# A change to a kernel

A Trainium2 kernel in Tile. Each change is traced through the code before it is run; then its result is given, and at the end why.

## The inputs

From the reference program:

~~~python
D_MODEL = 1024
BATCH = 1
SEQ = 512
DEPTH = 1
GRID_W = 64
HEAD_DIM = 64
NA_HEADS = 8
NA_KH_MAX = 8
NA_KW = 16
NA_QBLK = 16
NA_BAND = 2 * NA_KW
NA_W = NA_HEADS * HEAD_DIM
GQA_HEADS = 8
GQA_KV_HEADS = 2
GQA_QBLK = 128
ROPE_THETA = 10000.0
GQA_Q_W = GQA_HEADS * HEAD_DIM
GQA_KV_W = GQA_KV_HEADS * HEAD_DIM
MEM_TOKENS = 256
MEM_HEADS = 4
MEM_HEAD_DIM = 128
MEM_W = MEM_HEADS * MEM_HEAD_DIM
N_BRANCH = 3
BRANCH_WIDTH = 512
GATE_W = N_BRANCH * D_MODEL
IN_W = 3 * NA_W + GQA_Q_W + 2 * GQA_KV_W + MEM_W + GATE_W
N_EXPERTS = 16
EC_CAPACITY_FACTOR = 2
D_FF_EXPERT = 1024
LN_EPS = 1e-5
RMS_EPS = 1e-6
DN_ALPHA = (2 * DEPTH) ** 0.25
DN_BETA = (8 * DEPTH) ** -0.25
NEG_INF = -1e30
kernel_name = "hybrid_natten_gqa_mem_ec_moe_deepnorm"
_drawn_inputs = setup_inputs
def setup_inputs(seed: int = 0) -> dict:
    key = jax.random.key(seed)
    ks = jax.random.split(key, 20)
    def nrm(k, shape, scale):
        return jax.random.normal(k, shape, jnp.float32) * scale
    return {
        "x": nrm(ks[0], (BATCH, SEQ, D_MODEL), 1.0),
        "mem": nrm(ks[1], (BATCH, MEM_TOKENS, D_MODEL), 1.0),
        "w_in": nrm(ks[2], (DEPTH, D_MODEL, IN_W), D_MODEL ** -0.5),
        "b_gate": nrm(ks[3], (DEPTH, GATE_W), 0.1),
        "na_rpb": nrm(ks[4], (DEPTH, NA_HEADS, 2 * NA_KH_MAX - 1, 2 * NA_KW - 1), 0.05),
        "gqa_q_gain": 1.0 + nrm(ks[5], (DEPTH, HEAD_DIM), 0.1),
        "gqa_k_gain": 1.0 + nrm(ks[6], (DEPTH, HEAD_DIM), 0.1),
        "w_mem_kv": nrm(ks[7], (DEPTH, D_MODEL, 2 * MEM_W), D_MODEL ** -0.5),
        "w_branch": nrm(ks[8], (DEPTH, N_BRANCH, BRANCH_WIDTH, D_MODEL), BRANCH_WIDTH ** -0.5),
        "w_out": nrm(ks[9], (DEPTH, D_MODEL, D_MODEL), D_MODEL ** -0.5 * DN_BETA),
        "ln1_g": 1.0 + nrm(ks[10], (DEPTH, D_MODEL), 0.1),
        "ln1_b": nrm(ks[11], (DEPTH, D_MODEL), 0.02),
        "w_router": nrm(ks[12], (DEPTH, D_MODEL, N_EXPERTS), D_MODEL ** -0.5),
        "w_gate_up": nrm(ks[13], (DEPTH, N_EXPERTS, D_MODEL, 2 * D_FF_EXPERT), D_MODEL ** -0.5),
        "w_down": nrm(ks[14], (DEPTH, N_EXPERTS, D_FF_EXPERT, D_MODEL), D_FF_EXPERT ** -0.5 * DN_BETA),
        "ln2_g": 1.0 + nrm(ks[15], (DEPTH, D_MODEL), 0.1),
        "ln2_b": nrm(ks[16], (DEPTH, D_MODEL), 0.02),
    }
def setup_inputs(seed=0):
    import zlib
    import numpy as np
    out = dict(_drawn_inputs(seed))
    spreads = {}
    factors = {'b_gate': 8.0,
     'na_rpb': 26.693,
     'gqa_q_gain': 8.0,
     'gqa_k_gain': 8.0,
     'ln1_b': 2.799,
     'ln2_b': 2.869}
    for name, (base, spread) in spreads.items():
        noise = np.random.default_rng([zlib.crc32(name.encode()), seed]).standard_normal(out[name].shape)
        drawn = base * np.exp(spread * noise) if base else spread * noise
        out[name] = __import__('jax').numpy.asarray(drawn.astype(out[name].dtype))
    for name, factor in factors.items():
        out[name] = (out[name] * factor).astype(out[name].dtype)
    return out
~~~

## The kernel

This version passes the check below. Parts that the changes do not touch are left out, as marked.

~~~python
import math
from contextlib import ExitStack
import concourse.bass as bass
import concourse.tile as tile
from concourse import mybir
from concourse.masks import make_identity
from concourse._compat import with_exitstack
F32 = mybir.dt.float32
F32R = mybir.dt.float32r
F16 = mybir.dt.float16
I32 = mybir.dt.int32
AF = mybir.ActivationFunctionType
ALU = mybir.AluOpType
AX = mybir.AxisListType
PSUM = bass.MemoryType.PSUM
P = 128
D = 1024
S = 512
KD = 8
NT = 4
NEXP = 16
CAP = 64
DN_ALPHA = 2.0 ** 0.25
LN_EPS = 1e-5
RMS_EPS = 1e-6
# ... lines 26 to 32 stand in the diff
LAST_ROWS = "bf"
# ... lines 34 to 40 stand in the diff
N_SINGLE = 51
N_PAIR = N_SINGLE + len(RING) - len(ONCE)
# ... lines 43 to 49 stand in the diff
    order = []
    for e in range(NEXP):
        lead = {NEXP - 2: 3, NEXP - 1: 1}.get(e, 4)
        order += [("gu", e, k) for k in range(lead)]
        if e:
            order += [("dn", e - 1, k) for k in range(4)]
        order += [("gu", e, k) for k in range(lead, KD)]
    return order + [("dn", NEXP - 1, k) for k in range(4)]
def expert_loads():
    order = expert_order()
    leave = {t: order.index(("gu", e, 0)) for t, e in LEAVE.items()}
    free, loads, tag, i = list(RING), [], [], 0
    for n in range(len(order)):
        while free and i < len(order):
            most = [w for a, w in WIDTHS if i >= a][-1]
            group = [g for g in (QUADS if i >= N_PAIR else PAIRS) if free[0] in g]
# ... lines 66 to 73 left out
            loads.append((i, tags))
# ... lines 75 to 78 left out
        if t not in ONCE and not (t in LEAVE and n >= leave[t]):
            free.append(t)
# ... lines 81 to 83 left out
def layer_kernel(ctx: ExitStack, tc: tile.TileContext, xt, xn, first0, wu, bgate, rpb, gains, wrt,
# ... lines 85 to 94 left out
    mp = mixers.enter_context(tc.tile_pool(name="mp", bufs=1, reuse_waits="tile"))
    ps = ctx.enter_context(tc.tile_pool(name="ps", bufs=1, space=PSUM))
    ctx.enter_context(tc.manual_schedule())
    def R(tag, shape, name, dt=F32, bufs=None):
        return (rp if tag in STAY else mp).tile(shape, dt, name=name, tag=tag, bufs=bufs)
    for t in PLACES:
        for q in PAIRED.get(t, (t,)):
            R(q, [P, 1024 if t in PAIRED else 2048], f"place{q}")
# ... lines 103 to 114 left out
    def RH(tag, name, dt=F32R):
        return Halves(*(R(tag + c, [P, 4, S], name + c, dt) for c in "ab"))
    turn = {"S": 0, "T": 0}
# ... lines 118 to 126 left out
    def hi_lo(hi, lo, src):
        nc.scalar.copy(hi, src)
        nc.vector.tensor_tensor(lo, src, hi.bitcast(F32), op=ALU.subtract)
# ... lines 130 to 141 left out
            twins[tag] = [R(tag, [P, 2, 1024], f"{tag}_twin", dt), 0]
        t = twins[tag]
        t[1] += 1
        return t[0][:, (t[1] - 1) % 2]
    def hi_tile(i):
        return R(("hi", "hiB", "hi3")[i % 3], [P, 1024], f"whi{i}", F32R)
    class Stream:
        AHEAD_DMA = 2
        def __init__(self):
            self.nd = 0
            self.ns = 0
# ... lines 153 to 166 stand in the diff
            else:
                t = twin("raw")
            nc.sync.dma_start(t, wu[i])
            self.raw[i] = t
            self.nd += 1
            for f in after.pop(i, ()):
                f()
        def _split(self):
            i = self.ns
            if i >= self.nd:
                self._dma()
            raw = self.raw.pop(i)
            if i in HOMES:
                both = R(HOMES[i], [P, 2, 1024], f"whl{i}", F32R)
                hi, lo = both[:, 0], both[:, 1]
            else:
                hi = hi_tile(i)
                lo = lo_tile(i)
            hi_lo(hi, lo, raw)
            self.hl[i] = (hi, lo)
            self.ns += 1
        def prefetch(self, n=2):
            while self.ns < min(self.stop, self.used + n):
# ... lines 190 to 196 stand in the diff
                self._split()
            r = [self.hl.pop(self.used + j) for j in range(n)]
            self.used += n
            return r
    def lo_tile(i):
        if i % 3 == 2:
            return R("lo2", [P, 1024], f"wlo{i}", F32R)
        return twin("lo", F32R)
    after = {}
    ws = Stream()
    fr = [R(t, [P, 2, 768], f"first{j}") for j, t in enumerate(("A2", "Ma"))]
    fh = [R(t, [P, 2, 768], f"firsth{j}", F32R) for j, t in enumerate(("A3", "E0"))]
    fl = [R(t, [P, 2, 768], f"firstl{j}", F32R) for j, t in enumerate(("A4", "Mb"))]
# ... lines 210 to 218 left out
    xh = RH("G0", "xh")
    xl = RH("G1", "xl")
    xr = [R("A0", [P, 4, S], "xr0"), R("A1", [P, 4, S], "xr1")]
    def load_x(c):
        nc.sync.dma_start(xr[c // 2][:, 2 * (c % 2):2 * (c % 2) + 2], xt[:, 2 * c:2 * c + 2])
    for i in range(4):
        nc.sync.dma_start(fr[i // 2][:, i % 2], first0[:, i])
    ws.nd = 1
    for _ in range(5):
        ws._dma()
    for c in range(4):
        load_x(c)
        ws._dma()
    for i in range(4):
        hi_lo(fh[i // 2][:, i % 2], fl[i // 2][:, i % 2], fr[i // 2][:, i % 2])
    ws.hl[0] = None
    ws.ns = 1
    def split_x(c):
        hi_lo(xh[:, 2 * c:2 * c + 2], xl[:, 2 * c:2 * c + 2], xr[c // 2][:, 2 * (c % 2):2 * (c % 2) + 2])
# ... lines 238 to 251 left out
    bg_t = consts[:, 480:504]
    nc.sync.dma_start(bg_t, bgate)
    nc.gpsimd.tensor_scalar(bg_t, bg_t, 0.5, None, op0=ALU.mult)
# ... lines 255 to 268 left out
    def t_unit(acc, u, rh, rl):
        h = u[0].rearrange("p (k c) -> p k c", k=KD)
        lo = u[1].rearrange("p (k c) -> p k c", k=KD)
        t_piece(acc, lambda k: h[:, k], lambda k: lo[:, k], rh, rl, KD)
    def n_chunk(acc, us, ah, al, m, hooks={}):
        c = slice(m * P, (m + 1) * P)
        for k in range(KD):
            hooks.get(k, lambda: None)()
            h = us[k // 4][0].rearrange("p (k c) -> p k c", k=4)[:, k % 4]
            lo = us[k // 4][1].rearrange("p (k c) -> p k c", k=4)[:, k % 4]
            nc.tensor.matmul(acc, ah[:, k, c], h, start=(k == 0), stop=False)
            nc.tensor.matmul(acc, ah[:, k, c], lo, start=False, stop=False)
# ... lines 281 to 292 left out
    ST = {}
    def g_mem():
        ST["A5"] = R("A5", [P, 2, 1024], "mkzs")
        ST["A6"] = R("A6", [P, 2, 1024], "mvzs")
        mk = R("bf", [P, 2, 4, 256], "mkT", F32R)
        mv = ST["A6"][:, 0].rearrange("p (m f) -> p m f", m=2)
        qm = [R(t, [P, 4, S], f"qmT{t}", F32R) for t in ("A2", "Ma")]
        ST.update(mkT=mk, mv=mv, qmT=qm)
        def k_item(h):
            u, = ws.take()
            ws.prefetch()
# ... lines 304 to 310 left out
            yield
            hi_lo(mk[:, 0, h], mk[:, 1, h], acc[:, :256])
        def q_item(h):
            u, = ws.take()
            ws.prefetch()
            acc = PB("mm", f"qm{h}")
            t_unit(acc, u, xh, xl)
            yield
            nc.scalar.activation(qm[0][:, h], acc, AF.Copy, scale=1.0 / math.sqrt(128.0))
            nc.vector.scalar_tensor_tensor(qm[1][:, h], acc, 1.0 / math.sqrt(128.0), qm[0][:, h].bitcast(F32),
                                           op0=ALU.mult, op1=ALU.subtract)
        def v_item(q):
            us = ws.take(2)
            for m in range(2):
                acc = PB("mm", f"mv{q}{m}")
                n_chunk(acc[:, :256], us, memh, meml, m)
                ws.prefetch(1 + m)
                if q == 0:
                    split_x(2 + m)
                yield
                nc.scalar.copy(mv[:, m, q * 256:(q + 1) * 256], acc[:, :256])
        for h in range(4):
            yield from k_item(h)
        for q in range(2):
            yield from v_item(q)
        for h in range(4):
            yield from q_item(h)
# ... lines 338 to 340 left out
    def rope_stages(q, zs, nh, which):
# ... lines 342 to 351 left out
        def s2():
            nc.vector.tensor_reduce(ss, sq, axis=AX.X, op=ALU.add)
# ... lines 354 to 358 left out
        def s4(part):
            z2 = zs.rearrange("p m (h i two) -> p m h i two", i=32, two=2)
            u2 = sqf[:, :n * 64].rearrange("p (m h i two) -> p m h i two", m=NT, i=32, two=2)
            t2 = t.rearrange("p (m h i two) -> p m h i two", m=NT, i=32, two=2)
# ... lines 363 to 365 left out
            if part == 0:
                for i in range(2):
                    nc.vector.tensor_tensor(t2[:, :, :, :, i], z2[:, :, :, :, i], cb, op=ALU.mult)
                    nc.vector.tensor_tensor(u2[:, :, :, :, i], z2[:, :, :, :, 1 - i], sb, op=ALU.mult)
            else:
                for i, op in enumerate((ALU.subtract, ALU.add)):
                    nc.vector.tensor_tensor(d2[:, :, :, :, i], t2[:, :, :, :, i], u2[:, :, :, :, i], op=op)
# ... lines 373 to 380 left out
        def sk(g):
            if not kT:
                kT.append(heads_T(0))
# ... lines 384 to 386 left out
            for o in (0, 64):
                nc.vector.tensor_tensor(klo[o:o + 64, g], src, khh[o:o + 64, g].bitcast(F32), op=ALU.subtract)
        def sq_(pair):
            hp = 2 * (q - 1) + pair
            tp = heads_T(pair)
            for h in range(2):
                src = tp[h * 64:h * 64 + 64]
                d = ST["qs"][hp // 2][:, 2 * (hp % 2) + h]
                hb = 64 * (hp // 2)
                lb = 64 - hb
                nc.scalar.copy(d[hb:hb + 64], src)
                nc.vector.tensor_tensor(d[lb:lb + 64], src, d[hb:hb + 64].bitcast(F32), op=ALU.subtract)
# ... lines 399 to 402 left out
    def g_gqa():
        kk = R("A7", [P, 4, S], "kk", F32R)
        b1t = R("B1", [P, 2, 1024], "vgt")
        vg = b1t[:, 0, :512].rearrange("p (m f) -> p m f", m=NT)
        ST.update(khh=kk[:, 0:2], klo=kk[:, 2:4], vg=vg, qs=(R("A4", [P, 4, S], "qs0", F32R), R("A8", [P, 4, S], "qs1", F32R)),
                  rope=(R("VS", [P, 1024], "ropesq"), b1t[:, 1]), zr=R("B0", [P, 2, 1024], "ropeout"))
        for q in range(3):
            us = ws.take(2)
            zs = ST["A5" if q % 2 else "A6"][:, 1, :512 if q == 0 else 1024].rearrange("p (m c) -> p m c", m=NT)
            for m in range(NT):
                acc = PB("mm", f"gq{q}{m}")
                n_chunk(acc[:, :256], us, xh, xl, m)
                ws.prefetch(2 if m == NT - 1 else 1)
                yield
# ... lines 417 to 422 left out
    def g_na_v():
        v = R("B0", [P, NT, S], "v_na")
        ST["v_na"] = v
        us = ws.take(4)
        for m in range(NT):
            acc = PB("mm", f"nv{m}")
            c = slice(m * P, (m + 1) * P)
            for k in range(KD):
                h, lo = (x.rearrange("p (k c) -> p k c", k=2)[:, k % 2] for x in us[k // 2])
                nc.tensor.matmul(acc, xh[:, k, c], h, start=(k == 0), stop=False)
                nc.tensor.matmul(acc, xh[:, k, c], lo, start=False, stop=False)
                nc.tensor.matmul(acc, xl[:, k, c], h, start=False, stop=(k == KD - 1))
                if k % 4 == 3:
                    if k == 3 and m:
                        ws.prefetch(min(m, 2))
                    yield
            nc.scalar.copy(v[:, m], acc)
        vs = R("VS", [P, 3, S], "v_shift")
        ST["v_shift"] = vs
        nc.sync.dma_start(vs[0:64], v[64:128, 0:3])
        nc.sync.dma_start(vs[64:128], v[0:64, 1:4])
# ... lines 444 to 457 stand in the diff
            nc.scalar.copy(both[:, 0], t)
# ... lines 459 to 469 stand in the diff
        hi_lo(*mixed["t4"], mixed.pop("raw4"))
        mixed["x11"] = quarter(xh.t[0], 0), quarter(xl.t[0], 0)
        for c in range(2):
            mixed[f"x2{c + 1}"] = quarter(xh.t[1], c), quarter(xl.t[1], c)
    class Couple:
        def __init__(self, p):
            self.p = p
            ws.ahead()
# ... lines 478 to 487 stand in the diff
                lo = R("lo2", [P, 1024], f"wlo{self.p}{n}", F32R) if i == 2 else twins["lo"][0][:, i]
                hl = R(("hi", "hiB", "hi3")[i], [P, 1024], f"whi{self.p}{n}", F32R), lo
            hi_lo(*hl, src.rearrange("p h c -> p (h c)"))
            self.cells[n] = hl
        def sums_pool(self):
            a, b, t = self.a, self.b, self.sums
            nc.gpsimd.tensor_tensor(t[:, 0], b[:, 0], b[:, 1], op=ALU.add)
            nc.gpsimd.tensor_tensor(b[:, 0], a[:, 0], b[:, 0], op=ALU.subtract)
        def first(self):
            self.cell("a", self.a)
            nc.vector.tensor_tensor(self.sums[:, 1], self.sums[:, 0], self.a[:, 0], op=ALU.subtract)
        def second(self):
            self.cell("c", self.sums)
        def third(self):
            self.cell("b", self.b)
        def last_sum(self):
            nc.vector.tensor_tensor(self.a[:, 1], self.a[:, 1], self.sums[:, 1], op=ALU.subtract)
        def fourth(self):
            self.cells["d"] = tuple(ST["rest"][:, self.p % 2, i] for i in range(2))
            hi_lo(*self.cells["d"], self.a[:, 1])
    def block(acc, cell, half, x, first=False, last=False):
        wh, wl = (w[:, half * 512:half * 512 + 512].rearrange("p (k c) -> p k c", k=4) for w in cell)
        th, tl = mixed[x]
        for k in range(4):
            nc.tensor.matmul(acc, wh[:, k], th[:, k], start=first and k == 0, stop=False)
            nc.tensor.matmul(acc, wh[:, k], tl[:, k], start=False, stop=False)
            nc.tensor.matmul(acc, wl[:, k], th[:, k], start=False, stop=last and k == 3)
    def g_couple(name, c, nxt, evx, evy):
        cells = c.cells
        x, y = (PB("mm", f"{name}{i}") for i in "xy")
        x0, x1, y0, y1 = x[:, :256], x[:, 256:], y[:, :256], y[:, 256:]
        xs, ys = ST["kept"][:, :512], ST["kept"][:, 512:1024]
        nxt(0)
        block(x0, cells["a"], 0, "x11", first=True)
        block(x1, cells["c"], 0, "t1", last=True)
        nc.scalar.copy(xs, x)
        nxt(1)
        block(y0, cells["c"], 1, "t2", first=True)
        block(y1, cells["b"], 1, "t4", last=True)
        nc.scalar.copy(ys, y)
        for i, j in ((ys[:, :256], xs[:, :256]), (xs[:, 256:], ys[:, :256]), (ys[:, 256:], ys[:, :256])):
            nc.gpsimd.tensor_tensor(i, i, j, op=ALU.add)
        nxt(2)
        yield
        block(x0, cells["a"], 1, "x21", first=True)
        block(x1, cells["d"], 0, "x22", last=True)
        nc.vector.tensor_tensor(x, x, xs, op=ALU.add)
        nxt(3)
        block(y0, cells["b"], 0, "t3", first=True, last=True)
        yield
        evx(x)
        nc.vector.tensor_tensor(y1, y0, xs[:, 256:], op=ALU.add)
        nc.vector.tensor_tensor(y0, y0, ys[:, 256:], op=ALU.add)
        evy(y)
    def gate_out(g, j, dst):
        return lambda acc: nc.scalar.activation(dst(), acc, AF.Tanh, bias=bg_t[:, g * 8 + j:g * 8 + j + 1], scale=0.5)
    def gate_piece(g, j, dst):
        u, = ws.take()
# ... lines 546 to 552 stand in the diff
        lo = u[1].rearrange("p (k c) -> p k c", k=4)[:, :, jj * P:(jj + 1) * P]
        t_piece(acc, lambda k: h[:, k], lambda k: lo[:, k], yh, yl, 4)
        return acc
    def g_branch(g, first, pre=None):
        if first:
            ST["macc"] = RH("M", "macc", F32)
        macc = ST["macc"]
        for jp in range(4):
            th = []
# ... lines 562 to 577 stand in the diff
                yield
                if first:
                    nc.vector.scalar_tensor_tensor(macc[:, j], th[jj], 1.0, acc, op0=ALU.add, op1=ALU.mult)
                else:
                    tmp = R("tmp", [P, S], f"tm{g}{j}", bufs=2)
                    nc.vector.scalar_tensor_tensor(tmp, th[jj], 1.0, acc, op0=ALU.add, op1=ALU.mult)
                    nc.gpsimd.tensor_tensor(macc[:, j], macc[:, j], tmp, op=ALU.add)
            if pre:
                yield from pre(jp)
    def g_na_qk(hp):
        if hp == 0:
            ST["nqk"] = R("A0", [P, 4, S], "nqk", F32R)
            ST["nklo"] = R("A1", [P, 2, S], "nklo", F32R)
        st, klo = ST["nqk"], ST["nklo"]
        for i in range(2):
            u, = ws.take()
            ws.prefetch()
            acc = PB("mm", f"nqk{hp}{i}")
            t_unit(acc, u, xh, xl)
            yield
            for h in range(2):
                hb = 64 * h
                lb = 64 - hb
                src = acc[hb:hb + 64]
                if i == 0:
                    q = st[:, h]
                    nc.scalar.activation(q[hb:hb + 64], src, AF.Copy, scale=0.125)
                    nc.vector.scalar_tensor_tensor(q[lb:lb + 64], src, 0.125, q[hb:hb + 64].bitcast(F32),
                                                   op0=ALU.mult, op1=ALU.subtract)
                else:
                    k = st[:, 2 + h]
                    nc.scalar.copy(k[hb:hb + 64], src)
                    nc.scalar.copy(k[lb:lb + 64], src)
                    for o in (hb, lb):
                        nc.vector.tensor_tensor(klo[o:o + 64, h], src, k[o:o + 64].bitcast(F32), op=ALU.subtract)
    def g_na_gates():
        sg = ST["sg"] = []
# ... lines 615 to 637 stand in the diff
        nc.vector.reciprocal(rc, sm)
        for h in range(2):
            nc.vector.tensor_scalar(heads(h), heads(h), rc[:, h:h + 1], None, op0=ALU.mult)
    class MemUnit:
        GROUP = 1
        def __init__(self, hp, m):
            self.hp, self.m = hp, m
        def S(self):
            self.s = PB("S", f"ms{self.hp}{self.m}", (P, 2, 256))
            for h in range(2):
                hh = 2 * self.hp + h
# ... lines 649 to 653 left out
        def soft(self):
# ... lines 655 to 657 left out
            nc.vector.tensor_reduce(nm, self.s, axis=AX.X, op=ALU.max, negate=True)
            for h in range(2):
                nc.scalar.activation(self.p[:, h], self.s[:, h], AF.Exp, bias=nm[:, h:h + 1],
# ... lines 661 to 663 left out
        def T(self):
            self.t = PB("T", f"mt{self.hp}{self.m}", (P, 4, P))
            for i in range(4):
                nc.tensor.transpose(self.t[:, i], self.p[:, i // 2, (i % 2) * P:(i % 2 + 1) * P], ident)
        def tev(self):
            self.pt = twin("PT")[:, :512].rearrange("p (k c) -> p k c", k=4)
            nc.vector.tensor_copy(self.pt, self.t)
        def PV(self, _):
            self.y = PB("Y", f"my{self.hp}{self.m}", (P, 2, P))
            for h in range(2):
                hh = 2 * self.hp + h
# ... lines 675 to 677 left out
        def yev(self, _):
            yh, yl = ST["y2"]
            d = (slice(None), slice(2 * self.hp, 2 * self.hp + 2), slice(self.m * P, (self.m + 1) * P))
            hi_lo(yh[d], yl[d], self.y)
    class GqaUnit:
        GROUP = 2
        def __init__(self, hp, m):
            self.hp, self.m = hp, m
        def S(self):
            self.s = []
            for h in range(2):
                g = self.hp // 2
                tok = slice(self.m * P, (self.m + 1) * P)
                q = ST["qs"][g][:, 2 * (self.hp % 2) + h, tok]
                s = PB("S", f"gs{self.hp}{self.m}{h}")
                nc.tensor.matmul(s, q, ST["khh"][:, g], start=True, stop=False)
                nc.tensor.matmul(s, q, ST["klo"][:, g], start=False, stop=True)
                self.s.append(s)
        def soft(self):
# ... lines 697 to 699 left out
            for h in range(2):
                nc.vector.tensor_reduce(nm[:, h:h + 1], self.s[h], axis=AX.X, op=ALU.max, negate=True)
                nc.scalar.activation(self.p[:, h], self.s[h], AF.Exp, bias=nm[:, h:h + 1],
# ... lines 703 to 705 left out
        def T(self):
            self.t = []
            for h in range(2):
                t = PB("T", f"gt{self.hp}{self.m}{h}", (P, 4, P))
                for kc in range(4):
                    nc.tensor.transpose(t[:, kc], self.p[:, h, kc * P:(kc + 1) * P], ident)
                self.t.append(t)
        def tev(self):
            self.pt = twin("PT").rearrange("p (h k c) -> p h k c", h=2, k=4)
            nc.vector.tensor_copy(self.pt[:, 0], self.t[0])
            nc.scalar.copy(self.pt[:, 1], self.t[1])
        def PV(self, group):
            self.y = PB("Y", f"gy{self.hp}{self.m}")
            kvh = self.hp // 2
            for j, u in enumerate(group):
                for kc in range(4):
                    for h in range(2):
                        nc.tensor.matmul(self.y[h * 64:h * 64 + 64, j * P:(j + 1) * P],
                                         ST["vg"][:, kc, kvh * 64:kvh * 64 + 64], u.pt[:, h, kc],
                                         start=(kc == 0), stop=(kc == 3))
        def yev(self, group):
            yh, yl = ST["y1"]
            n = len(group) * P
# ... lines 729 to 735 stand in the diff
                nc.sync.dma_start(bf[p0:p0 + 57:8], bass.AP(
                    tensor=rpb.tensor, offset=rpb.offset + 2 * hp * 8 * 63 + 15 - 8 * bq - c,
                    ap=[[64 * 63, 8], [63, 16], [1, 48]]))
        bm = R("A8" if hp % 2 == 0 else "B1", [P, 2, 3, 256], f"bm{hp}")
        for ty in range(3):
            for h in range(2):
                nc.gpsimd.tensor_tensor(
                    bm[:, h, ty].rearrange("p (b r c) -> p r b c", b=4, r=8),
                    bf[:, h, :, 16 - 8 * ty:48 - 8 * ty].rearrange("p r (b c) -> p r b c", b=4),
                    mask_t[:, ty, None, :].to_broadcast([P, 8, 32]).rearrange("p r (b c) -> p r b c", b=4),
                    op=ALU.add)
        ST[f"bm{hp}"] = bm
    class NaUnit:
        BLK = (0, 1, 3, 4)
        GROUP = 2
        def __init__(self, hp, cp2):
            self.hp, self.cp2 = hp, cp2
            self.id = f"{hp}{cp2}"
        def S(self):
            self.s = [PB("S", f"ns{self.id}{h}", (P, 2, 256)) for h in range(2)]
# ... lines 756 to 763 left out
        def soft(self):
# ... lines 765 to 767 left out
            bm = ST[f"bm{self.hp}"]
            for h in range(2):
                nc.vector.tensor_tensor(self.p[:, h], self.s[h], bm[:, h, self.cp2:self.cp2 + 2], op=ALU.add)
                nc.vector.tensor_reduce(nm[:, h], self.p[:, h], axis=AX.X, op=ALU.max, negate=True)
                for i in range(2):
                    nc.scalar.activation(self.p[:, h, i], self.p[:, h, i], AF.Exp, bias=nm[:, h, i:i + 1],
# ... lines 774 to 786 left out
        def tev(self):
            self.pt = twin("PT").rearrange("p (h k c) -> p h k c", h=2, k=4)
# ... lines 789 to 794 left out
        def products(self, y):
            for i in range(2):
                cb = 2 * self.cp2 + i
                for kc in range(2):
# ... lines 799 to 802 left out
                    for h in range(2):
                        hh = 2 * self.hp + h
                        nc.tensor.matmul(y[h * 64:h * 64 + 64, i], vt[:, hh * 64:hh * 64 + 64],
                                         self.pt[:, h, 2 * i + kc], start=(kc == 0), stop=(kc == 1))
        def yev(self, group):
            yh, yl = ST["y0"]
            n = 2 * len(group)
            d = (slice(None), self.hp, slice(2 * self.cp2 * P, (2 * self.cp2 + n) * P))
            hi_lo(yh[d].rearrange("p (i c) -> p i c", i=n), yl[d].rearrange("p (i c) -> p i c", i=n), self.y[:, :n])
    class Attn:
# ... lines 813 to 818 left out
        def step(self):
# ... lines 820 to 825 left out
            if u:
                u.S()
# ... lines 828 to 846 left out
        def drain(self):
            while self.step():
                pass
    at = Attn()
    def run(gen, every=0.0, delay=0):
        acc = -every * delay
        for _ in gen:
            acc += every
            while acc >= 1.0:
                acc -= 1.0
                at.step()
            if bg:
                bg.pop(0)()
    class Ring:
        def __init__(self):
            self.order = expert_order()
            self.loads = expert_loads()
            self.free = set(RING)
# ... lines 865 to 870 left out
            self.limit = N_SINGLE
        def group(self, groups, limit):
            self.limit = limit
            self.pairs = {t: (f"W{PAIRS.index(g[:2])}", 2048 * len(g), 2048 * j) for g in groups for j, t in enumerate(g)}
            self.upto(len(self.order))
        def place(self, tags, name):
            if self.pairs and tags[0] in self.pairs:
                tag, size, at = self.pairs[tags[0]]
                if at == 0:
                    self.wide = R(tag, [P, size], name)
                return self.wide[:, at:at + 2048 * len(tags)]
            return R(tags[0], [P, 2048], name)
        def load(self):
# ... lines 884 to 891 left out
            else:
                full = self.place(tags, name)
# ... lines 894 to 904 left out
        def upto(self, n):
            while self.loads and self.n < n and self.free.issuperset(self.loads[0][1]) and self.n < self.limit:
                self.load()
        def more(self, limit):
            self.upto(min(limit, self.n + 1))
# ... lines 910 to 917 left out
    for i in range(3):
        after[N_UNITS - 12 + i] = [lambda: ring.more(3)]
    after[N_UNITS - 8] = [lambda: ring.more(10)] * 4
    after[N_UNITS - 7] = [lambda: ring.more(10)] * 3
    run(g_mem())
    ST["y2"] = (R("A0", [P, 4, S], "ymh", F32R), R("A1", [P, 4, S], "yml", F32R))
    at.add([MemUnit(hp, m) for hp in range(2) for m in range(NT)])
    run(g_gqa(), 0.85)
    at.drain()
    dump("ymh", ST["y2"][0].bitcast(F32))
    ST["y1"] = (R("A2", [P, 4, S], "ygh", F32R), R("A3", [P, 4, S], "ygl", F32R))
    at.add([GqaUnit(hp, m) for hp in range(4) for m in range(NT)])
# ... lines 930 to 940 stand in the diff
    ST["y0"] = (R("A5", [P, 4, S], "ynh", F32R), R("A6", [P, 4, S], "ynl", F32R))
    def between(jp):
        while at.units:
            at.step()
        if jp < 3:
            na_bias(jp + 1)
            yield from g_na_qk(jp + 1)
            at.add([NaUnit(jp + 1, i) for i in range(2)])
    run(g_branch(1, False, between), 0.5)
    rt = R("bf", [P, 32, 64], "rt")
# ... lines 951 to 978 left out
    def router_scale():
        nc.vector.tensor_reduce(fold, ident.rearrange("p (j e) -> p e j", e=32)[:, :NEXP], axis=AX.X, op=ALU.add)
        for i, w in enumerate((wg_t, wb_t)):
            nc.vector.tensor_tensor(w, wr_t, lnT[:, i, :, None].to_broadcast([P, KD, NEXP]), op=ALU.mult)
            nc.vector.tensor_reduce(wsum[:, i], w.rearrange("p k e -> p e k"), axis=AX.X, op=ALU.add)
    def router_sums():
        wps.append(PB("S", "wps")[:, :2 * NEXP])
# ... lines 986 to 991 left out
    run(g_na_gates(), 1.0)
# ... lines 993 to 995 left out
    mhl = [R(t, [P, 2, KD, P], f"mhl{m}", F32R) for m, t in enumerate(("G0a", "G0b", "G1a", "G1b"))]
    macc = ST["macc"]
    def g_na_proj():
        for jp in range(4):
            u, = ws.take()
            ws.prefetch()
            for jj in range(2):
                j = 2 * jp + jj
                acc = proj_piece(u, jj, *ST["y0"], f"pr0{j}")
                yield
                tmp = R("tmp", [P, S], f"tm0{j}", bufs=2)
                nc.vector.scalar_tensor_tensor(tmp, ST["sg"][j // 4][:, j % 4], 1.0, acc, op0=ALU.add, op1=ALU.mult)
                nc.vector.tensor_tensor(tmp, tmp, macc[:, j], op=ALU.add)
                for m in range(NT):
                    nc.scalar.copy(mhl[m][:, 0, j], tmp[:, m * P:(m + 1) * P])
                    nc.gpsimd.tensor_tensor(mhl[m][:, 1, j], tmp[:, m * P:(m + 1) * P], mhl[m][:, 0, j].bitcast(F32),
                                            op=ALU.subtract)
# ... lines 1013 to 1015 left out
    def load_x1(h):
        X1.append(R("M" + "ab"[h], [P, 2, D], f"x1{h}"))
# ... lines 1018 to 1020 left out
    for i, f in enumerate((lambda: load_x1(0), lambda: load_x1(1), lambda: ring.more(11), lambda: ring.more(12),
                           lambda: ring.more(13))):
        after[N_UNITS - 5 + i] = [f]
    run(g_na_proj())
# ... lines 1025 to 1060 left out
    def row_scale(ms, nq):
# ... lines 1062 to 1064 left out
        yield
        nc.vector.tensor_scalar(rs_v[:, c], mvs[:, c, 1], 4.0 * LN_EPS, None, op0=ALU.add)
        rsqrt_pool(rs_y[:, c], rs_v[:, c])
        yield
    def affinity(ms):
# ... lines 1070 to 1074 left out
        nc.vector.tensor_reduce(nmx[:, c], lgA[:, c], axis=AX.X, op=ALU.max, negate=True)
        for m in ms:
            nc.scalar.activation(ex[m], lgA[:, m], AF.Exp, bias=nmx[:, m:m + 1], accum_out=sme[:, m:m + 1])
        yield
# ... lines 1079 to 1081 left out
        yield
# ... lines 1083 to 1102 left out
    def x1_norm(m):
        scaled = dict(bias=nb_t[:, m:m + 1], scale=r13[:, m:m + 1])
# ... lines 1105 to 1115 left out
    def x1_low(m):
        for t, c in zip(normed.pop(m), COLS):
            nc.gpsimd.tensor_tensor(part(1, m)[:, c], t, part(0, m)[:, c], op=ALU.subtract)
    def wo_part(acc, m, u, kp, c, n, hooks={}):
        h, lo = (x.rearrange("p (k c) -> p k c", k=2) for x in u)
        for k in range(2):
# ... lines 1122 to 1124 left out
            nc.tensor.matmul(acc, mhl[m][:, 0, kk], lo[:, k, c:c + n], start=False, stop=False)
            nc.tensor.matmul(acc, mhl[m][:, 1, kk], h[:, k, c:c + n], start=False, stop=(kk == KD - 1))
    accs = [PB(("mm", "mm", "mm", "Y")[m], f"wo{m}") for m in range(NT)]
    for kp in range(4):
        u, = ws.take()
        ws.prefetch(2)
# ... lines 1131 to 1139 left out
    us = ws.take(2)
    ws.prefetch(2)
    us += ws.take(2)
    ring.upto(N_EARLY + 6)
    def w_rest(m, c, n, q, hooks={}):
        acc = PB("S", f"woc{m}{c}")
# ... lines 1146 to 1148 left out
    def rounds(src, lead, dst, back):
        for r in range(8):
            win = src[:, lead - 8 * (r + 1) if lead else 0:]
            b = 56 - 8 * r if back else 8 * r
            t = fresh[:, b:b + 8] if back and r == 0 else dst[:, b:b + 8]
            old = fresh[:, 56:] if lead and r == 0 else win
            nc.vector.max(out=t, in_=old)
            yield
            if r < 7:
                nc.vector.match_replace(out=win, in_to_replace=t, in_values=old, imm_value=-1.0)
                yield
# ... lines 1160 to 1184 left out
    def third():
        r_fold(2)
        steps(f2, seg, seg, f2, seg, seg, seg)
    w_rest(3, 256, 256, 2, {1: third, 4: lambda: r_transpose(3, 4, 2)})
# ... lines 1189 to 1205 left out
    def split_aff():
# ... lines 1207 to 1210 left out
        nc.gpsimd.tensor_tensor(b, a, aff3[:, :, :, 0], op=ALU.subtract)
        nc.scalar.copy(aff3[:, :, :, 1], b)
        nc.gpsimd.tensor_tensor(aff3[:, :, :, 2], b, aff3[:, :, :, 1], op=ALU.subtract)
    keep_warm(29)
    ring.upto(len(RING))
    dump("aff", aff)
    all_of(rounds(a23, 64, top, False))
    rev = PB("S", "rev")[:NEXP, :64]
# ... lines 1219 to 1221 left out
    nc.vector.tensor_reduce(cut, rev, axis=AX.X, op=ALU.min)
    thp = PB("S", "thp")
# ... lines 1224 to 1228 left out
    cnp = PB("S", "cnp", (P, NT, 2, NEXP))
    def count(a, b, block, first=False):
        nc.tensor.matmul(a.rearrange("p m a e -> p (m a e)"), tri_t[:, block], b.rearrange("p m a e -> p (m a e)"),
                         start=first, stop=False)
# ... lines 1233 to 1270 left out
    def gather_block(pr, f):
# ... lines 1272 to 1275 left out
        g = PB({3: "S", 4: "T"}.get(f, "mm"), f"ga{pr}{f}", ix=int(pr == 0))[:, :P]
# ... lines 1277 to 1281 left out
        if f % 2:
            nc.scalar.activation(xs[:, f], g, AF.Identity, bias=lnT[:, 1, f:f + 1], scale=gT[:, f:f + 1])
        else:
            nc.vector.tensor_scalar(xs[:, f], g, gT[:, f:f + 1], lnT[:, 1, f:f + 1], op0=ALU.mult, op1=ALU.add)
    def gather_gates(pr):
# ... lines 1287 to 1293 left out
        for j in range(2):
            for b in (0, 64):
                nc.vector.tensor_reduce(gw[b:b + 64, j:j + 1], gp[j * 64:j * 64 + 64, 3 * j:3 * j + 3], axis=AX.X, op=ALU.add)
# ... lines 1297 to 1302 left out
    def gate_up(e, ks):
        pr, i = divmod(e, 2)
        if ks[0] == 0:
            GU[e] = tuple(PB(t, f"{n}{e}", ix=0 if e == NEXP - 1 and t == "S" else e % 2) for t, n in (("S", "g"), ("T", "u")))
# ... lines 1307 to 1324 left out
    def act_h(e):
        g, u = GU.pop(e)
        HT[e] = th = R("t", [P, 512], f"h{e}")
        nc.scalar.activation(th, g, AF.Tanh, scale=0.5)
# ... lines 1329 to 1345 left out
    def products(e, ys, first, hooks={}):
        hT = HT.pop(e)
        for k in range(4):
            w = ring.get("dn", e, k)
            for j in range(2):
                hooks.get((k, j), lambda: None)()
                hf, c = divmod(2 * k + j, 4)
                for o in range(2):
                    nc.tensor.matmul(ys[o][o * 64:o * 64 + 64], hT[:, c, hf * 64:hf * 64 + 64],
                                     w[j][:, o * 512:(o + 1) * 512],
                                     start=(first and k == 0 and j == 0), stop=(k == 3 and j == 1))
            ring.done("dn", e, k)
    def down(e):
# ... lines 1359 to 1361 left out
        if ep == 0:
            both = R("lo", [P, 2, D], f"y{pr}", F32R)
# ... lines 1364 to 1370 left out
    def slots_T(pr, other):
        gp = PB("S", f"gT{pr}", (P, NT, P), ix=other)
# ... lines 1373 to 1378 left out
    def acc_of(m):
        if m // 2 not in ACC:
            ACC[m // 2] = R("G1a" if m < 2 else "G1b", [P, 2, D], f"acc{m // 2}")
# ... lines 1382 to 1388 left out
    class Residual:
# ... lines 1390 to 1397 left out
        def add(self, h):
            c = slice(h * 512, (h + 1) * 512)
            for mp in range(2):
                hi, lo = parts(mp)
                nc.vector.tensor_tensor(self.part(mp, h), hi[:, :, c], lo[:, :, c], op=ALU.add)
        def scale(self, h):
# ... lines 1404 to 1410 left out
    def combine(pr, other, banks={3: "S", 4: "T"}):
# ... lines 1412 to 1435 left out
    def last_tables():
        ids = (ident[:, 0:64], ident[:, 64:128])
        for h in range(2):
            c = slice(h * 64, h * 64 + 64)
            nc.vector.tensor_tensor(ST["pair"][:, c], ids[0], ids[1], op=ALU.add)
            nc.vector.tensor_tensor(ST["diff"][:, c], ids[h], ids[1 - h], op=ALU.subtract)
# ... lines 1442 to 1448 left out
        ST.update(half=half, base=base)
# ... lines 1450 to 1452 left out
    def last_own():
# ... lines 1454 to 1458 left out
        yield
        at = PB("S", "rowat", ix=1)
# ... lines 1461 to 1465 left out
    class Rows:
        def __init__(self):
            self.sums, self.sq = (late_small(2 * NT).rearrange("p (o m) -> p o m", o=2) for _ in range(2))
# ... lines 1469 to 1499 left out
        def down(self):
            ys = PB("Y", f"y{E - 1}a"), PB("T", f"y{E - 1}b", ix=0)
            self.yy = R("lo", [P, 2, D], "ye", F32R)[:, 0]
# ... lines 1503 to 1505 left out
        def combine(self, m):
            for o, (_, c) in enumerate(HALVES):
# ... lines 1508 to 1510 left out
                nc.vector.scalar_tensor_tensor(a, a, 1.0, cb, op0=ALU.mult, op1=ALU.add, accum_out=self.sums[:, o, m:m + 1])
            nm = self.nm[:, m:m + 1]
            nc.vector.tensor_scalar(nm, self.sums[:, 0, m:m + 1], self.sums[:, 1, m:m + 1], -1.0 / D, op0=ALU.add, op1=ALU.mult)
            for o, (_, c) in enumerate(HALVES):
                nc.scalar.activation(ST["junk"], acc_of(m)[:, c], AF.Square, bias=nm, accum_out=self.sq[:, o, m:m + 1])
# ... lines 1516 to 1529 left out
    def last_rows(h, hT):
# ... lines 1531 to 1543 left out
        nc.vector.scalar_tensor_tensor(x, fin, t[:, 0:1], ST["gB"], op0=ALU.subtract, op1=ALU.mult)
        nc.vector.scalar_tensor_tensor(x, x, y, ST["bB"], op0=ALU.mult, op1=ALU.add)
        nc.gpsimd.indirect_dma_start(out.rearrange("p m (h n) -> (p m h) n", h=2),
                                     bass.IndirectOffsetOnAxis(ap=ST["rowat"], axis=0), x, None,
                                     bounds_check=2 * S - 1, oob_is_err=False)
# ... lines 1549 to 1555 left out
    for e in range(NEXP):
        if e == 0:
            for k in range(KD):
# ... lines 1559 to 1561 left out
                elif k == KD - 2:
                    gather_gates(0)
        elif e < NEXP - 2:
            odd = e % 2
            if e == 3:
                mixers.close()
                wide = ExitStack()
                mp = wide.enter_context(tc.tile_pool(name="wp", bufs=1, reuse_waits="tile"))
                ring.group(PAIRS, N_PAIR)
            for k in range(4):
                if k == 3:
# ... lines 1573 to 1577 left out
                    if e == 2:
                        res.rows(0)
                        res.rows(1, (("S", 1), ("T", 1)))
# ... lines 1581 to 1594 left out
            if e == 2:
                res.scale(0)
                res.scale(1)
# ... lines 1598 to 1605 left out
            if e == 4:
                wide.close()
                mp = ctx.enter_context(tc.tile_pool(name="qp", bufs=1, reuse_waits="tile"))
                ring.group(QUADS, len(ring.order))
            for k in range(4, KD):
                gate_up(e, (k,))
        elif e == NEXP - 2:
            gate_up(e, (0,))
            ST["fin"] = PB("S", "fin", ix=1)
# ... lines 1615 to 1662 left out
def _expert_stream(gu, dn):
# ... lines 1664 to 1667 left out
    for i, tags in expert_loads():
        blocks.append(np.concatenate([unit[order[j][0]](*order[j][1:]) for j in range(i, i + len(tags))], -1).reshape(-1))
    return np.concatenate(blocks)
def _prep(inp):
# ... lines 1672 to 1685 left out
    def pu(g, jp):
        return w_br[g][:, jp * 256:(jp + 1) * 256].reshape(4, 128, 256).swapaxes(0, 1).reshape(128, 1024)
# ... lines 1688 to 1693 left out
    for jp in range(4):
        units += [gate(2, 2 * jp), gate(2, 2 * jp + 1), pu(2, jp)]
    units += [wide(w_in, 1024, kp) for kp in range(4)]
    qk = lambda hp: [tu(w_in, hp * 128), tu(w_in, 512 + hp * 128)]
    units += qk(0)
    for jp in range(4):
        units += [gate(1, 2 * jp), gate(1, 2 * jp + 1), pu(1, jp)]
        if jp < 3:
            units += qk(jp + 1)
# ... lines 1703 to 1716 left out
    for ty in range(3):
        v = -8 * ty + np.arange(32)[None, :]
        lo = s - 8
        lo = np.maximum(lo, 0) if ty == 0 else (np.minimum(lo, 0) if ty == 2 else lo)
# ... lines 1721 to 1744 left out
def kernel(**inputs):
# ... lines 1746 to 1751 left out
    for name in _ORDER:
        a = np.ascontiguousarray(prep[name])
        arrays[f"in_{name}"] = a
        args.append(nc.dram_tensor(f"in_{name}", a.shape, mybir.dt.from_np(a.dtype), kind="ExternalInput").ap())
    args.append(nc.dram_tensor("out_0", (128, 4, 1024), F32, kind="ExternalOutput").ap())
# ... lines 1757 to 1761 left out
~~~

## The check

Each version is built for the chip and then run in the instruction-level simulator with its race detector on. The run must end, and the outputs must be finite and agree with the reference within bounds. A version can fail by a data race, a semaphore race, a deadlock, NaN or inf, wrong values, a read of memory that it has not written, or a refusal by the build. The simulator fills memory that was never written with NaN and refuses most reads of bytes that still belong to an earlier tile. Tile gives a tile its slot at its first write; tiles of one tag take their slots in the order in which the code first writes them, while other ready work may be reordered; a deadlock over slots is found when the kernel is built. The race detector takes semaphore waits and drains, with what follows from them, as order. Queue order serves between TensorE's matmuls and transposes, except in the row-tile case below; on another engine it does not order a compute instruction's write after an earlier compute instruction's read, whatever the distance. It also counts as data races, when nothing orders them, two engines on one PSUM bank and 32-partition quadrant, reads included; two matmuls from different row tiles of one tiling mode into one bank and quadrant; and two Pool instructions in which different Q7 cores both read or both write the same 16 partitions, the cores being counted from each operand's start partition. A wait on an engine's compute instruction covers its earlier compute instructions. Most reads of SBUF or PSUM bytes last written under another tensor's name are refused, padding included.

## Change 1, to the kernel above

~~~diff
--- before.py
+++ after.py
@@ -26,7 +26,7 @@
 NEG = -1e30
 RSQRT_SEED = float(0x5F3759DF)
 N_UNITS = 74
-RING = ("P", "PT", "B1", "E0", "A4", "A2", "A3", "A0", "A8", "A1", "A5", "A6", "B0", "VS", "raw", "G0a", "G0b", "G1a", "lo", "X",
+RING = ("P", "PT", "B1", "E0", "A4", "A2", "A3", "A0", "B0", "A1", "A5", "A6", "A8", "VS", "raw", "G0a", "G0b", "G1a", "lo", "X",
         "A7", "G1b", "N", "bf")
 ONCE = ("G1a", "G1b", "lo")
 LEAVE = {"N": 10, "bf": 10}
@@ -34,7 +34,7 @@
 OWN_ROWS = "N"
 PAIRED = {"X": ("hi3", "lo2"), "N": ("hm", "hiB")}
 STAY = ("Ma", "Mb", "hi", "t", "tmp", "oh", "lo", "G1a", "G1b")
-QUADS = (("A3", "A0", "A8", "A1"), ("A5", "A6", "B0", "VS"), ("raw", "G0a", "G0b", "X"), ("P", "PT", "B1", "E0"))
+QUADS = (("A3", "A0", "B0", "A1"), ("A5", "A6", "A8", "VS"), ("raw", "G0a", "G0b", "X"), ("P", "PT", "B1", "E0"))
 PAIRS = tuple(q[i:i + 2] for q in QUADS for i in (0, 2)) + (("A4", "A2"),)
 QUADS += PAIRS[-1:]
 PLACES = QUADS[0] + QUADS[1] + QUADS[2] + ("A7", "N", "bf") + QUADS[3] + QUADS[4]
@@ -43,7 +43,7 @@
 WIDTHS = ((0, 1), (N_SINGLE, 2), (N_PAIR, 4), (112, 2), (182, 1))
 N_EARLY = 12
 HOMES = {30: "E0", 31: "A5", 32: "A6", 33: "bf", N_UNITS - 1: "A7"}
-COUPLES = range(54, 62, 2)
+COUPLES = range(56, 62, 2)
 X_SCALE = 1024.0
 A_SCALE = 16384.0
 def expert_order():
@@ -153,14 +153,14 @@
             self.used = 0
             self.raw = {}
             self.hl = {}
-            self.stop = COUPLES[0]
+            self.stop = self.limit = COUPLES[0]
         def _dma(self):
             i = self.nd
             if 2 <= i < 10:
                 if i % 2 == 0:
                     self.wide = R(("A7", "A8", "B0", "B1")[i // 2 - 1], [P, 2, 1024], f"raw{i}")
                 t = self.wide[:, i % 2]
-            elif i - i % 2 in COUPLES[1::2]:
+            elif i - i % 2 in COUPLES[::2]:
                 if i % 2 == 0:
                     self.wide = R("B1", [P, 2, 1024], f"raw{i}")
                 t = self.wide[:, i % 2]
@@ -190,7 +190,7 @@
                 self._split()
             self.ahead()
         def ahead(self):
-            while self.nd < min(N_UNITS, self.ns + self.AHEAD_DMA):
+            while self.nd < min(self.limit, self.ns + self.AHEAD_DMA):
                 self._dma()
         def take(self, n=1):
             while self.ns < self.used + n:
@@ -444,14 +444,15 @@
     def quarter(t, c):
         return t[:, :, c * 256:c * 256 + 256]
     mixed = {}
+    xq = []
+    def load_x_again():
+        for h in range(2):
+            xq.append(R(("A5", "A6")[h], [P, 4, S], f"xq{h}"))
+            nc.sync.dma_start(xq[h], xt[:, 4 * h:4 * h + 4])
     def mix_x():
-        xq = [R(t, [P, 4, S], f"xq{t}") for t in ("A5", "A6")]
-        for h in range(2):
-            nc.sync.dma_start(xq[h], xt[:, 4 * h:4 * h + 4])
         x11, x12, x21, x22 = (quarter(xq[h], c) for h in range(2) for c in range(2))
         t12 = R("A7", [P, 2, 4, 256], "mix12")
         t1, t2 = t12[:, 0], t12[:, 1]
-        t4 = spare.rearrange("p (k c) -> p k c", k=4)
         def split(i, tag, t):
             both = R(tag, [P, 2, 4, 256], f"mx{i}", F32R)
             mixed[f"t{i}"] = both[:, 0], both[:, 1]
@@ -459,11 +460,17 @@
             nc.gpsimd.tensor_tensor(both[:, 1], t, both[:, 0].bitcast(F32), op=ALU.subtract)
         nc.vector.tensor_tensor(t1, x12, x11, op=ALU.subtract)
         nc.vector.tensor_tensor(t2, x22, t1, op=ALU.subtract)
-        nc.vector.tensor_tensor(t4, x21, t2, op=ALU.subtract)
-        nc.gpsimd.tensor_tensor(x12, x22, x12, op=ALU.subtract)
+        nc.vector.tensor_tensor(x12, x22, x12, op=ALU.subtract)
         split(1, "E0", t1)
         split(2, "A4", t2)
         split(3, "A7", x12)
+    def mix_raw():
+        t4 = ST["kept"][:, :1024].rearrange("p (k c) -> p k c", k=4)
+        x21 = [quarter(x.t[1], 0).bitcast(F32) for x in (xh, xl)]
+        t2 = [t.bitcast(F32) for t in mixed["t2"]]
+        nc.vector.tensor_tensor(t4, x21[0], t2[0], op=ALU.subtract)
+        nc.vector.tensor_tensor(t4, t4, x21[1], op=ALU.add)
+        nc.vector.tensor_tensor(t4, t4, t2[1], op=ALU.subtract)
         mixed["raw4"] = t4
     def mix_last():
         mixed["t4"] = quarter(xh.t[0], 1), quarter(xl.t[0], 1)
@@ -478,10 +485,10 @@
             i = COUPLES[p]
             self.a, self.b = (ws.raw.pop(j).rearrange("p (h c) -> p h c", h=2) for j in (i, i + 1))
             self.cells = {}
-            self.sums = (ST["kept"][:, 1024:] if p else spare).rearrange("p (h c) -> p h c", h=2)
+            self.sums = ST["kept"][:, 1024:].rearrange("p (h c) -> p h c", h=2)
         def cell(self, n, src):
             i = "acb".index(n)
-            if self.p % 2:
+            if self.p % 2 == 0:
                 both = R(("A2", "A0", "A3")[i], [P, 2, 1024], f"whl{self.p}{n}", F32R)
                 hl = both[:, 0], both[:, 1]
             else:
@@ -546,7 +553,7 @@
         ws.prefetch()
         acc = PB("mm", f"gate{g}{j}")
         t_unit(acc, u, xh, xl)
-        return lambda: nc.scalar.activation(dst, acc, AF.Tanh, bias=bg_t[:, g * 8 + j:g * 8 + j + 1], scale=0.5)
+        return lambda: gate_out(g, j, dst)(acc)
     def proj_piece(u, jj, yh, yl, nm):
         acc = PB("mm", nm)
         h = u[0].rearrange("p (k c) -> p k c", k=4)[:, :, jj * P:(jj + 1) * P]
@@ -562,16 +569,11 @@
             for jj in range(2):
                 t = hm[:, :S] if jj else R("t", [P, S], f"th{g}{jp}{jj}")
                 th.append(t)
-                ev = gate_piece(g, 2 * jp + jj, t)
+                ev = gate_piece(g, 2 * jp + jj, lambda t=t: t)
                 yield
                 ev()
             u, = ws.take()
             ws.prefetch()
-            if g == 1 and jp == 3:
-                mix_last()
-                ST["couple"] = c = Couple(0)
-                for f in (c.sums_pool, c.first, c.second, c.last_sum):
-                    f()
             for jj in range(2):
                 j = 2 * jp + jj
                 acc = proj_piece(u, jj, *ST[f"y{g}"], f"pr{g}{j}")
@@ -615,23 +617,36 @@
         def place(j):
             def f():
                 if j % 4 == 0:
-                    sg.append(R(("B0", "VS")[j // 4], [P, 4, S], f"sg{j // 4}"))
+                    sg.append(R(("A8", "VS")[j // 4], [P, 4, S], f"sg{j // 4}"))
                 return sg[j // 4][:, j % 4]
             return f
         ST["kept"] = R("A1", [P, 2048], "kept")
-        ST["rest"] = R("A8", [P, 2, 2, 512], "rest", F32R)
-        c = ST["couple"]
-        c.third()
+        c, ws.limit = None, N_UNITS
+        for j in range(2):
+            ev = gate_piece(0, j, place(j))
+            if j == 0:
+                c = Couple(0)
+                c.sums_pool()
+                c.first()
+                mix_raw()
+            else:
+                c.second()
+                c.third()
+            yield
+            ev()
+        mix_last()
+        ST["rest"] = R("B0", [P, 2, 2, 512], "rest", F32R)
+        c.last_sum()
         c.fourth()
-        for p in range(4):
+        for p in range(3):
             ws.ns = ws.used = COUPLES[p] + 2
-            if p < 3:
+            if p < 2:
                 n = Couple(p + 1)
                 nxt = [then(n.sums_pool, n.first), n.second, n.third, then(n.last_sum, n.fourth)]
             else:
                 ws.stop = N_UNITS
                 nxt = [lambda: ws.prefetch(1), lambda: None, lambda: ws.prefetch(2), lambda: None]
-            yield from g_couple(f"gate0{p}", c, lambda i: nxt[i](), *(gate_out(0, j, place(j)) for j in (2 * p, 2 * p + 1)))
+            yield from g_couple(f"gate0{p}", c, lambda i: nxt[i](), *(gate_out(0, j, place(j)) for j in (2 * p + 2, 2 * p + 3)))
             c = n
     def recip_norm(pt, sm, heads):
         rc = small([P, 2], "rc")
@@ -729,7 +744,7 @@
             d = (slice(None), self.hp, slice(self.m * P, self.m * P + n))
             hi_lo(yh[d], yl[d], self.y[:, :n])
     def na_bias(hp):
-        bf = bias[:, :768].rearrange("p (h r c) -> p h r c", h=2, r=8)
+        bf = R("bf", [P, 2, 8, 48], f"bf{hp}")
         for bq in range(2):
             for c in range(8):
                 p0 = bq * 64 + c
@@ -930,11 +945,10 @@
     run(g_branch(2, True), 1.0, 4)
     run(g_na_v(), 1.0)
     at.drain()
-    bias = R("bf", [P, 2048], "bias")
-    spare = bias[:, 768:1792]
+    load_x_again()
     na_bias(0)
+    run(g_na_qk(0))
     mix_x()
-    run(g_na_qk(0))
     at.add([NaUnit(0, i) for i in range(2)])
     dump("vg", ST["vg"]); dump("v_na", ST["v_na"])
     dump("ygh", ST["y1"][0].bitcast(F32))
~~~

### Trace

1. The hunks, in order.
   - `RING`, `QUADS`: tags A8 and B0 trade positions.
   - `COUPLES` becomes 56, 58, 60 (was 54 to 60).
   - `Stream`: new `limit`, equal to `COUPLES[0]`, used in `ahead`; the B1 test uses `COUPLES[::2]`.
   - `mix_x`: the loads move to `load_x_again` (A5, A6); t4 moves to `mix_raw`, in `kept[:, :1024]` (A1); the x12 subtraction moves from Pool to vector.
   - `Couple`: sums always in `kept[:, 1024:]`; the parity in `cell` flips.
   - `gate_piece`: evicts through `gate_out`, `dst` now callable; `g_branch` passes lambdas and loses its `mix_last`/`Couple(0)` block.
   - `g_na_gates`: sg0 in A8, rest in B0, two plain gates, three couples.
   - `na_bias`: own `bf` tile per hp; `bias` and `spare` disappear.
   - Main line: `load_x_again`, `na_bias(0)`, `g_na_qk(0)`, `mix_x`.

2. Unit numbers. Memory takes 4+4+4, GQA 6 (18), branch 2 takes 12 (30), na_v 4 (34), qk(0) 2 (36), branch 1 12 plus 6 for qk(1..3), giving 54. Units 54 to 61 are therefore the eight gates of branch 0. Can 54 and 55 be used as plain gates with no host change? The packing lines are left out, but `Couple` reads unit i as `"p (h c)"`, h=2, and `block` splits each half as `(k c)`, k=4. The sums b0+b1, a0-b0, S1-a0, a1-S2 are Winograd's S1, S3, S2, S4 with unit i as row 1 and unit i+1 as row 2; `evx` writes gate j and `evy` gate j+1. So unit i is eight k-blocks of 128 columns for gate j, which is exactly what `t_unit` reads.

3. Stream by hand. Until the gates, stop = limit = 56, so splits and DMAs end at unit 55: `hi` and a lo twin for 54, `hiB` and the other twin for 55. Three consecutive units hold only two with i%3 != 2, so two lo slots suffice. In `g_na_gates`, `ws.limit = N_UNITS`; `take` gives 54 (used 55, ns 56), and `prefetch` reaches `ahead`, with nd < min(74, 58): units 56 and 57 load into B1. `Couple(0)` pops 56, 57. Unit 55 is taken next. At p=0, ns=used=58 and `Couple(1)` loads 58, 59 into the raw twin; at p=1, 60 and 61 go to a new B1 tile, after `c.fourth()` of couple 0 has read the old one. At p=2 stop is 74 and prefetch resumes at 62. `COUPLES[::2]` is 56, 60, the same units as the old `[1::2]`, and `p % 2 == 0` selects the same pairs for A2, A0, A3. All pops find their entries.

4. B1 held bm3. Could the DMA of 56 wait on a `soft` traced behind `c.first()` on vector? The old generator also loaded 56, 57 and ran `n.first` through `nxt(0)` before its first yield. The new code does both before its first yield, and the preceding `run` calls have the same yields, so no reader of bm3 moved to the other side. `Attn.step` is mostly left out; only this equality of position is visible.

5. B0 held v_na, read by the PV products. `rest` is first written by `c.fourth()` after two yields, hence two `at.step()` calls at every=1.0. The old first write to B0 was `evx`, after the two yields of `g_couple`: also two steps. The difference is that vector too now waits there, for the lo half. That would matter only if a PV reader came in a third step, and the lines that fix the depth are left out. Between(3) empties `at.units` before the generator starts, so nothing printed puts a reader there. A small residue remains.

6. A8: bm2 was its last tile; NaUnits of hp 2 were drained in between(2). `place(0)` creates sg0 at the first `ev()`, and `place(4)` creates sg1 in VS at p=1, later than B0. A1, A2, A0, A3 (nklo, y1, nqk) have their last readers in units whose S is done, or in branch 1 projections, all traced before.

7. Does `mix_last` destroy activations still needed? It overwrites `xh.t[0]`, `xl.t[0]` columns 256:512. `gate_piece(0, 0)` and `gate_piece(0, 1)` issue their matmuls before it, and no later plain gate exists. Tile orders the write after the TensorE reads.

8. `mix_raw`: t4 = x21h - t2h + x21l - t2l. x21 is `t[1]`, columns 0:256, intact; t2 is the A4 tile written by `split(2, ...)` and kept for `block(y0, ..., "t2")`. Both exist under those names. The value equals x21 - t2 up to the lo rounding, so the sign expected by "t4" is kept. Operands are SBUF fp32 views at partition 0, [P, 4, 256] each; legal on VectorE, same start quadrant. `mix_last` pops raw4 before `g_couple` writes xs and ys over those columns. sums sit in columns 1024:2048, disjoint; couple 0's last read of them (`last_sum`) precedes `Couple(1).sums_pool`.

9. `mix_x`: x12 is rewritten in place on vector after t1 read it. t2 needs t1, so a wait on t1 stands between; the Trainium skill says a same-engine read-after-write is not safe by DRAIN alone, and Tile supplies that wait. T3 = x22 - x12 is unchanged. The old A7 tile is read by splits 1 and 2 before split 3 takes its slot.

10. `load_x_again` writes A5, A6 after `g_na_v` consumed whl31 and whl32 and after `at.drain()`. y0 takes A5, A6 after `mix_x`. Running `g_na_qk(0)` in between touches A0, A1, hi/lo tiles and mm banks only. Every xq byte used has been loaded.

11. `bf` tiles: p0 runs 0 to 7 and 64 to 71, with slices p0:p0+57:8, so all 128 partitions are written; 2*8*48 = 768 columns are all filled by [8, 16, 48] sources. Tile makes bf1's DMAs wait for Pool's reads of bf0. `rt` follows in tag bf. No printed use of `bias` as a tile, or of `spare`, remains.

12. Late binding: `lambda t=t: t` fixes t per trip, and `dst()` is called inside `gate_out`. Eviction of gates 0 and 1 precedes `mix_last`. mm allocations stay at 2 + 3*2 = 8, yields at 2 + 3*2 = 8, so bank turns, `at` steps and `bg` pops keep their numbers.

13. Ring rename: A8 and B0 have equal 2048-float places, and `PLACES`, `PAIRS` and `expert_loads` derive from the lists. The ninth early load is now B0, which held rest, free after the couples. The thirteenth is A8, holding sg0; formerly these roles were A8 and B0. The host stream uses the same function. Space does not grow.

14. Weighing: no fault is established. The riskiest new access is the write of `rest` over v_na's slot in B0, closed by the two yields before `c.fourth()`, with the unseen pipeline depth as residue; next is `mix_last` on xh, closed by both `gate_piece` calls before it. The forecast is a pass.

Verdict before the run: it passes the check (chance of passing: 86 in 100).

### Result

The version passed the check.

## Why change 1 passed

A near version deadlocked:

~~~text
DeadlockException: Deadlock detected!
Tile rt_3498 (needed by I-3501, InstDMACopy from kernel.py::963) is waiting for a slot of tag 'bf' of pool 'mp' (bufs=1); all of that tag's slots are held by bias_2362.
If the tiles on a line above must be live at the same time, raise bufs= for their tag or give some of them another tag.
  line 1767, in kernel: with tile.TileContext(nc) as tc:
~~~

From that version to this one:

~~~diff
--- before.py
+++ after.py
@@ -454,5 +454,4 @@
         t12 = R("A7", [P, 2, 4, 256], "mix12")
         t1, t2 = t12[:, 0], t12[:, 1]
-        t4 = spare.rearrange("p (k c) -> p k c", k=4)
         def split(i, tag, t):
             both = R(tag, [P, 2, 4, 256], f"mx{i}", F32R)
@@ -462,9 +461,15 @@
         nc.vector.tensor_tensor(t1, x12, x11, op=ALU.subtract)
         nc.vector.tensor_tensor(t2, x22, t1, op=ALU.subtract)
-        nc.vector.tensor_tensor(t4, x21, t2, op=ALU.subtract)
         nc.vector.tensor_tensor(x12, x22, x12, op=ALU.subtract)
         split(1, "E0", t1)
         split(2, "A4", t2)
         split(3, "A7", x12)
+    def mix_raw():
+        t4 = ST["kept"][:, :1024].rearrange("p (k c) -> p k c", k=4)
+        x21 = [quarter(x.t[1], 0).bitcast(F32) for x in (xh, xl)]
+        t2 = [t.bitcast(F32) for t in mixed["t2"]]
+        nc.vector.tensor_tensor(t4, x21[0], t2[0], op=ALU.subtract)
+        nc.vector.tensor_tensor(t4, t4, x21[1], op=ALU.add)
+        nc.vector.tensor_tensor(t4, t4, t2[1], op=ALU.subtract)
         mixed["raw4"] = t4
     def mix_last():
@@ -624,4 +629,5 @@
                 c.sums_pool()
                 c.first()
+                mix_raw()
             else:
                 c.second()
@@ -739,5 +745,5 @@
             hi_lo(yh[d], yl[d], self.y[:, :n])
     def na_bias(hp):
-        bf = bias[:, :768].rearrange("p (h r c) -> p h r c", h=2, r=8)
+        bf = R("bf", [P, 2, 8, 48], f"bf{hp}")
         for bq in range(2):
             for c in range(8):
@@ -940,6 +946,4 @@
     run(g_na_v(), 1.0)
     at.drain()
-    bias = R("bf", [P, 2048], "bias")
-    spare = bias[:, 768:1792]
     load_x_again()
     na_bias(0)
~~~

The easiest place to break was tag `bf`, which has one slot. `rt = R("bf", [P, 32, 64], "rt")` is written after branch 1 and before `run(g_na_gates(), 1.0)`. The change moves `mix_last()` into that generator, so `raw4` is read after `rt` in the code.

In the near version `raw4` is `spare`, inside `bias`. The message says `rt_3498`, needed by a DMA, waits for `bf`, whose only slot `bias_2362` holds. The printed code supplies the late holder: `hi_lo(*mixed["t4"], mixed.pop("raw4"))`. The circle is likely closed on the DMA queue: the loads of units 56 and 57 stand behind the `rt` DMA, and `mix_last()` follows the vector work that needs them. The message does not name that pair.

The passing version puts t4 in `ST["kept"][:, :1024]` (A1), built by `mix_raw()` from xh, xl and the split t2. `bf = R("bf", [P, 2, 8, 48], f"bf{hp}")` leaves the tag holding only bias tables, and their last reader, the Pool additions of `na_bias(3)`, is traced before `rt`. The kernel before the change also kept t4 in `bias`, but ran `mix_last()` inside `g_branch(1, ...)` at `jp == 3`, before `rt`.

The rule, that a slot frees only after its tile's last access, is how Tile releases a tile; the message shows only that the slot was still held.

On a chip. No chip run of this version is shown, and a pass in the simulator leaves that open.

The trace in hindsight. The forecast was right. Steps 8 and 11 come nearest: t4 in `kept`, and "`rt` follows in tag bf". Neither asks whether a `bf` tile outlives the first write of `rt`, so the real danger was closed without being named.

Step 10 is false in "touches A0, A1, hi/lo tiles and mm banks only": `g_na_qk(0)` also calls `ws.prefetch()`, whose `_dma` fills `twin("raw")`. That tag is apart from A5 and A6, so its conclusion stands.

Steps 4, 5 and 6 lean on the left-out `Attn.step`. The pass settles for this build the doubt about `rest` over v_na in B0.

To carry over. When a change moves the last read of a tile later, check whether another tile of the same single-slot tag is first written between the old and the new place, and what its waiting write holds up on its queue.
